# A change to a kernel

A Trainium2 kernel in Tile. Each change is traced through the code before it is run; then its result is given, and at the end why.

## The inputs

From the reference program:

~~~python
D_MODEL = 2048
BATCH = 1
SEQ = 256
DEPTH = 2
GRID_W = 64
POOL_WINDOWS = (2, 4, 8, 16)
POOL_GROUPS = 4
POOL_GROUP_W = D_MODEL // 16
POOL_W = POOL_GROUPS * POOL_GROUP_W
ATT_HEAD_DIM = 128
ATT_HEADS = (D_MODEL - POOL_W) // ATT_HEAD_DIM
ATT_KV_HEADS = 4
ATT_GROUP = ATT_HEADS // ATT_KV_HEADS
Q_W = ATT_HEADS * ATT_HEAD_DIM
KV_W = ATT_KV_HEADS * ATT_HEAD_DIM
Q_BLOCK = 128
ROPE_THETA = 10000.0
AB_IN_W = POOL_W + Q_W + 2 * KV_W
AB_OUT_W = POOL_W + Q_W
MLSTM_HEADS = 8
MLSTM_HEAD_DIM = D_MODEL // MLSTM_HEADS
MLSTM_W = MLSTM_HEADS * MLSTM_HEAD_DIM
MLSTM_CHUNK = 64
C_IN_W = 4 * MLSTM_W + 4 * MLSTM_HEADS
FORGET_BIAS = 3.0
D_FF = 5632
CONV_WIDTH = 3
NORM_EPS = 1e-6
kernel_name = "hybrid_pool_gqa_mlstm_convffn_encoder"
_drawn_inputs = setup_inputs
def setup_inputs(seed: int = 0) -> dict:
    key = jax.random.key(seed)
    ks = jax.random.split(key, 20)
    n_even = (DEPTH + 1) // 2
    n_odd = DEPTH // 2
    f32 = jnp.float32
    def dense(k, shape, fan_in):
        return jax.random.normal(k, shape, f32) * (fan_in ** -0.5)
    def gain(k, shape):
        return 1.0 + 0.02 * jax.random.normal(k, shape, f32)
    x = jax.random.normal(ks[0], (BATCH, SEQ, D_MODEL), f32)
    norm_mix = gain(ks[1], (DEPTH, D_MODEL))
    norm_ffn = gain(ks[2], (DEPTH, D_MODEL))
    w_in_ab = dense(ks[3], (n_even, D_MODEL, AB_IN_W), D_MODEL)
    pool_w = dense(ks[4], (n_even, POOL_GROUPS, POOL_GROUP_W, POOL_GROUP_W), POOL_GROUP_W)
    pool_scale = gain(ks[5], (n_even, POOL_W))
    q_norm = gain(ks[6], (n_even, ATT_HEAD_DIM))
    k_norm = gain(ks[7], (n_even, ATT_HEAD_DIM))
    w_out_ab = dense(ks[8], (n_even, AB_OUT_W, D_MODEL), AB_OUT_W)
    w_in_c = dense(ks[9], (n_odd, D_MODEL, C_IN_W), D_MODEL)
    gate_base = jnp.array([0.0, FORGET_BIAS, 0.0, FORGET_BIAS], f32)[None, :, None]
    b_gate_c = (gate_base + 0.1 * jax.random.normal(ks[10], (n_odd, 4, MLSTM_HEADS), f32)).reshape(
        n_odd, 4 * MLSTM_HEADS
    )
    h_norm_c = gain(ks[11], (n_odd, MLSTM_W))
    w_out_c = dense(ks[12], (n_odd, MLSTM_W, D_MODEL), MLSTM_W)
    w_up = dense(ks[13], (DEPTH, D_MODEL, 2 * D_FF), D_MODEL)
    conv_w = dense(ks[14], (DEPTH, CONV_WIDTH, 2 * D_FF), CONV_WIDTH)
    conv_b = 0.02 * jax.random.normal(ks[15], (DEPTH, 2 * D_FF), f32)
    w_down = dense(ks[16], (DEPTH, D_FF, D_MODEL), D_FF)
    return {
        "x": x,
        "norm_mix": norm_mix,
        "norm_ffn": norm_ffn,
        "w_in_ab": w_in_ab,
        "pool_w": pool_w,
        "pool_scale": pool_scale,
        "q_norm": q_norm,
        "k_norm": k_norm,
        "w_out_ab": w_out_ab,
        "w_in_c": w_in_c,
        "b_gate_c": b_gate_c,
        "h_norm_c": h_norm_c,
        "w_out_c": w_out_c,
        "w_up": w_up,
        "conv_w": conv_w,
        "conv_b": conv_b,
        "w_down": w_down,
    }
def setup_inputs(seed=0):
    import zlib
    import numpy as np
    out = dict(_drawn_inputs(seed))
    spreads = {}
    factors = {'pool_scale': 4.151,
     'q_norm': 8.0,
     'k_norm': 8.0,
     'h_norm_c': 23.05,
     'norm_ffn': 3.138,
     'conv_b': 3.208}
    for name, (base, spread) in spreads.items():
        noise = np.random.default_rng([zlib.crc32(name.encode()), seed]).standard_normal(out[name].shape)
        drawn = base * np.exp(spread * noise) if base else spread * noise
        out[name] = jnp.asarray(drawn.astype(out[name].dtype))
    for name, factor in factors.items():
        out[name] = (out[name] * factor).astype(out[name].dtype)
    return out
~~~

## The kernel

This version passes the check below. Parts that the changes do not touch are left out, as marked.

~~~python
from contextlib import ExitStack
import numpy as np
import concourse.bass as bass
import concourse.tile as tile
from concourse import mybir
from concourse._compat import with_exitstack
F32 = mybir.dt.float32
F32R = mybir.dt.float32r
AF = mybir.ActivationFunctionType
ALU = mybir.AluOpType
AX = mybir.AxisListType
PSUM = bass.MemoryType.PSUM
P = 128
D = 2048
S = 256
KT = D // P
GRID_W = 64
THETA = 10000.0
EPS = 1e-6
HD = 128
HEADS = 12
KVH = 4
GROUP = HEADS // KVH
WINDOWS = (2, 4, 8, 16)
MH = 8
MD = 256
DFF = 5632
FT = DFF // P
FCH = [8, 8, 8, 8, 8, 4]
CH = 8
NEG = -1.0e30
ATT_PARTS = [[4 + h for h in range(8)], [0, 1, 2, 3], [4 + h for h in range(8, 12)]]
ML_PARTS = [list(range(12)), list(range(12, 16))]
C_GAIN = 0
C_ID = 64
C_ONE = C_ID + P
C_CONV = C_ONE + P
C_PSC = C_CONV + 2 * 88 * 4
C_HN = C_PSC + 4
NC_ALL = C_HN + 16
A_QN = 0
A_COS = A_QN + 512
A_PW = A_COS + 512
A_INV = A_PW + 512
NC_ATT = A_INV + 1024
M_MSK = 0
M_BG = M_MSK + 512
NC_ML = M_BG + 32
class Stream:
    def __init__(self, nc, wpool, spool, srcs, load_ahead, split_ahead):
        self.nc, self.wpool, self.spool, self.srcs = nc, wpool, spool, srcs
        self.la, self.sa = load_ahead, split_ahead
        self.w, self.hl = {}, {}
        self.n_load = self.n_split = self.at = 0
    def _load(self):
        i = self.n_load
        w = self.wpool.tile([P, CH * P], F32, tag="w", name=f"w{i}")
        self.nc.sync.dma_start(w, self.srcs[i])
        self.w[i] = w
        self.n_load += 1
    def _split(self):
        i = self.n_split
        w = self.w.pop(i)
        hl = self.spool.tile([P, 2, CH * P], F32R, tag="hl", name=f"hl{i}")
        self.nc.scalar.copy(hl[:, 0, :], w)
        self.nc.vector.tensor_sub(hl[:, 1, :], w, hl[:, 0, :].bitcast(F32))
        self.hl[i] = hl
        self.n_split += 1
    def ahead(self, i):
        n = len(self.srcs)
        while self.n_load < min(n, i + self.la + 1):
            if self.n_load >= self.n_split + self.la - self.sa + 1:
                self._split()
            self._load()
        while self.n_split < min(n, i + self.sa + 1):
            self._split()
    def next(self):
        i = self.at
        self.ahead(i)
        self.at += 1
        return self.hl.pop(i)
@with_exitstack
def trunk(ctx: ExitStack, tc: tile.TileContext, xT, call, catt, cml, wgate, weights, out):
    nc = tc.nc
    v, a, g, pe = nc.vector, nc.scalar, nc.gpsimd, nc.tensor
    def pool(name, bufs, **kw):
        return ctx.enter_context(tc.tile_pool(name=name, bufs=bufs, **kw))
    cp = pool("const", 1)
    xp = pool("xres", 1)
    actp = pool("act", 1)
    wp = pool("wraw", 6)
    sp = pool("wsplit", 4)
    smp = pool("small", 2)
    mmp = pool("mm", 2, space=PSUM)
    psp = pool("ps", 4, space=PSUM)
    cst = cp.tile([P, NC_ALL], F32, tag="call", name="cst")
    a.dma_start(cst[:, :C_CONV], call[:, :C_CONV])
    x = xp.tile([P, KT, S], F32, tag="x", name="x")
    st = Stream(nc, wp, sp, weights, 5, 2)
    for i in range(4):
        nc.sync.dma_start(x[:, 4 * i : 4 * i + 4, :], xT[:, 4 * i : 4 * i + 4, :])
        st.n_load < 3 and st._load()
    a.dma_start(cst[:, C_CONV:], call[:, C_CONV:])
    ident = cst[:, C_ID : C_ID + P]
    ones = cst[:, C_ONE : C_ONE + P]
    def gain(n, k):
        c = C_GAIN + n * KT + k
        return cst[:, c : c + 1]
    def mm(out_, lhsT, rhs, start, stop):
        pe.matmul(out_, lhsT, rhs, start=start, stop=stop, skip_group_check=True)
    def rsqrt(ss, n, scale, name):
        t = smp.tile([P, n], F32, tag=f"rv{n}", name=f"rv_{name}")
        v.tensor_scalar(t, ss, scale, EPS, ALU.mult, ALU.add)
        y = smp.tile([P, n], F32, tag=f"ry{n}", name=f"ry_{name}")
        g.tensor_tensor(y, t, mhalf[:, :n], ALU.pow)
        e = smp.tile([P, n], F32, tag=f"re{n}", name=f"re_{name}")
        v.tensor_mul(e, y, y)
        v.tensor_mul(e, e, t)
        v.tensor_scalar(e, e, -0.5, 1.5, ALU.mult, ALU.add)
        v.tensor_mul(e, e, y)
        return e
    mhalf = cp.tile([P, 8], F32, tag="mhalf", name="mhalf")
    v.memset(mhalf, -0.5)
    class Norm:
        def __init__(self, n):
            self.n = n
            self.xx = actp.tile([P, KT, 2, S], F32R, tag="A", name=f"xx{n}")
            self.acc = smp.tile([P, S], F32, tag="acc", name=f"acc{n}")
            self.done = 0
        def add(self, k, cnt):
            n = self.n
            for j in range(k, k + cnt):
                a.activation(self.xx[:, j, 0, :], x[:, j, :], AF.Copy, scale=gain(n, j))
                v.scalar_tensor_tensor(
                    self.xx[:, j, 1, :], x[:, j, :], gain(n, j),
                    self.xx[:, j, 0, :].bitcast(F32), ALU.mult, ALU.subtract)
                if self.done == 0:
                    a.activation(self.acc, x[:, j, :], AF.Square)
                else:
                    sq = smp.tile([P, S], F32, tag="sq", name=f"sq{n}_{j}")
                    a.activation(sq, x[:, j, :], AF.Square)
                    g.tensor_add(self.acc, self.acc, sq)
                self.done += 1
        def finish(self):
            n = self.n
            pt = psp.tile([P, 512], F32, tag="ps", name=f"nps{n}")
            for t in range(2):
                mm(pt[:, t : t + 1], self.acc[:, t * P : t * P + P], ones[:, 0:1], True, True)
            self.rcol = rsqrt(pt[:, 0:2], 2, 1.0 / D, f"n{n}")
            dg = smp.tile([P, 2, P], F32, tag="sq", name=f"dg{n}")
            for t in range(2):
                v.tensor_scalar_mul(dg[:, t, :], ident, self.rcol[:, t : t + 1])
            pr = psp.tile([P, 512], F32, tag="ps", name=f"npr{n}")
            mm(pr[:, 0:S], ones, dg.rearrange("p a b -> p (a b)"), True, True)
            self.R = smp.tile([P, S], F32, tag="R", name=f"R{n}")
            v.tensor_copy(self.R, pr[:, 0:S])
    def stat_group(act, kts, name):
        ps = mmp.tile([P, 2, 2, S], F32, tag="mm", name=name)
        stat_part(ps, act, kts, True, True)
        return ps
    def stat_part(ps, act, kts, first, last):
        n = len(kts)
        hl = None
        for i, k in enumerate(kts):
            if i % 4 == 0:
                hl = st.next()
            src = act(k)
            for m in range(2):
                c = ((i % 4) * 2 + m) * P
                mm(ps[:, m].rearrange("p a b -> p (a b)"), hl[:, 0, c : c + P],
                   src.rearrange("p a b -> p (a b)"), first and i == 0, False)
                mm(ps[:, m, 1, :], hl[:, 1, c : c + P], src[:, 0, :], False, last and i == n - 1)
    def mov_group(act, name):
        ps = mmp.tile([P, 2, 512], F32, tag="mm", name=name)
        hl = None
        for k in range(KT):
            if k % 2 == 0:
                hl = st.next()
            src = act(k)
            c = (k % 2) * 512
            for t in range(2):
                xh, xl = src[:, 0, t * P : t * P + P], src[:, 1, t * P : t * P + P]
                mm(ps[:, t, :], xh, hl[:, 0, c : c + 512], k == 0, False)
                mm(ps[:, t, :], xh, hl[:, 1, c : c + 512], False, False)
                mm(ps[:, t, :], xl, hl[:, 0, c : c + 512], False, k == KT - 1)
        return ps
    def gather(tp, ps, name):
        tb = tp.tile([P, 2, S], F32, tag="tb", name=f"tb_{name}")
        a.copy(tb, ps[:, :, 1, :])
        v.tensor_add(tb, ps[:, :, 0, :], tb)
        return tb
    def bc(ap, n):
        return ap.unsqueeze(1).to_broadcast([ap.shape[0], n, ap.shape[1]])
    def out_proj(cat, norm, tp, name, parts):
        pss = [mmp.tile([P, 2, 2, S], F32, tag="mm", name=f"op{name}_{i}") for i in range(2)]
        for i, kts in enumerate(parts):
            for ps in pss:
                stat_part(ps, cat, kts, i == 0, i == len(parts) - 1)
        for d2 in range(KT // 2):
            ps = pss[d2] if d2 < 2 else stat_group(cat, sum(parts, []), f"op{name}_{d2}")
            u = gather(tp, ps, f"op{name}_{d2}")
            xs = x[:, 2 * d2 : 2 * d2 + 2, :]
            g.tensor_add(xs, xs, u)
            norm.add(2 * d2, 2)
    def attention_layer(norm, nxt):
        with ExitStack() as es:
            def lp(name, bufs):
                return es.enter_context(tc.tile_pool(name=name, bufs=bufs, reuse_waits="tile"))
            kp, tp, t1p = lp("att_c", 1), lp("att_t", 2), lp("att_1", 1)
            kc = tp.tile([P, A_PW], F32, tag="rot", name="katt")
            a.dma_start(kc, catt[:, :A_PW])
            catb = [actp.tile([P, 8, 2, S], F32R, tag=f"B{i}", name=f"cat{i}") for i in range(2)]
            def cat(k):
                return catb[k // 8][:, k % 8]
            tab = kp.tile([P, 4, 2, P], F32, tag="tab", name="tab")
            for i in range(4):
                gn = kc[:, A_QN + i * P : A_QN + (i + 1) * P]
                tr = kc[:, A_COS + (i % 2) * 2 * P : A_COS + (i % 2 + 1) * 2 * P]
                g.tensor_mul(tab[:, i], tr.rearrange("p (t d) -> p t d", t=2), bc(gn, 2))
            def block(ps, ti, dst, name):
                rot = tp.tile([P, 2, 512], F32, tag="rot", name=f"rot_{name}")
                for t in range(2):
                    q0 = tp.tile([P, 512], F32, tag="q0", name=f"q0_{name}{t}")
                    a.activation(q0, ps[:, t, :], AF.Copy, scale=norm.rcol[:, t : t + 1])
                    sq = t1p.tile([P, 512], F32, tag="qsq", name=f"qsq_{name}{t}")
                    g.tensor_mul(sq, q0, q0)
                    ss = smp.tile([P, 4], F32, tag="qss", name=f"qss_{name}{t}")
                    v.tensor_reduce(ss, sq.rearrange("p (h d) -> p h d", h=4), AX.X, ALU.add)
                    rq = rsqrt(ss, 4, 1.0 / HD, f"q{name}{t}")
                    t2 = t1p.tile([P, 512], F32, tag="qt2", name=f"qt2_{name}{t}")
                    q4 = q0.rearrange("p (h a b c) -> p h a b c", h=4, a=2, b=2)
                    o4 = t2.rearrange("p (h a b c) -> p h a b c", h=4, a=2, b=2)
                    gs = tab[:, ti + 1, t].rearrange("p (a b c) -> p a b c", a=2, b=2)
                    for b in range(2):
                        gb = gs[:, :, b, :].unsqueeze(1).to_broadcast([P, 4, 2, 32])
                        v.tensor_mul(o4[:, :, :, b, :], q4[:, :, :, 1 - b, :], gb)
                    r = rot[:, t, :]
                    g.tensor_mul(r.rearrange("p (h d) -> p h d", h=4),
                                 q0.rearrange("p (h d) -> p h d", h=4), bc(tab[:, ti, t], 4))
                    g.tensor_add(r, r, t2)
                    r4 = r.rearrange("p (h d) -> p h d", h=4)
                    v.tensor_mul(r4, r4, rq.unsqueeze(2).to_broadcast([P, 4, P]))
                for h2 in range(2):
                    tr = psp.tile([P, 2, S], F32, tag="ps", name=f"tr_{name}{h2}")
                    for h in range(2):
                        for t in range(2):
                            c = (2 * h2 + h) * P
                            pe.transpose(tr[:, h, t * P : t * P + P], rot[:, t, c : c + P], ident)
                    d = dst(h2)
                    a.copy(d[:, 0], tr)
                    v.tensor_sub(d[:, 1], tr, d[:, 0].bitcast(F32))
            def head(h, qt, hh, kt, vt):
                kv = h // GROUP
                sc = psp.tile([P, 2, S], F32, tag="ps", name=f"sc{h}")
                for t in range(2):
                    q_h = qt[:, 0, hh, t * P : t * P + P]
                    q_l = qt[:, 1, hh, t * P : t * P + P]
                    mm(sc[:, t, :], q_h, kt[:, 0, kv, :], t == 0, False)
                    mm(sc[:, t, :], q_h, kt[:, 1, kv, :], False, False)
                    mm(sc[:, t, :], q_l, kt[:, 0, kv, :], False, t == 1)
                scale = HD ** -0.5
                mx = smp.tile([P, 2], F32, tag="mx", name=f"mx{h}")
                v.tensor_reduce(mx, sc, AX.X, ALU.max)
                v.tensor_scalar_mul(mx, mx, -scale)
                pr = tp.tile([P, 2, S], F32, tag="pr", name=f"pr{h}")
                sm = smp.tile([P, 2], F32, tag="sm", name=f"sm{h}")
                for t in range(2):
                    a.activation(pr[:, t, :], sc[:, t, :], AF.Exp, bias=mx[:, t : t + 1], scale=scale,
                                 accum_out=sm[:, t : t + 1])
                v.reciprocal(sm, sm)
                for t in range(2):
                    v.tensor_scalar_mul(pr[:, t, :], pr[:, t, :], sm[:, t : t + 1])
                tr = psp.tile([P, 2, S], F32, tag="ps", name=f"ptr{h}")
                for s_ in range(2):
                    for t in range(2):
                        pe.transpose(tr[:, s_, t * P : t * P + P], pr[:, t, s_ * P : s_ * P + P], ident)
                pt = tp.tile([P, 2, 2, S], F32R, tag="pt", name=f"pt{h}")
                a.copy(pt[:, 0], tr)
                v.tensor_sub(pt[:, 1], tr, pt[:, 0].bitcast(F32))
                ov = psp.tile([P, 2, S], F32, tag="ps", name=f"ov{h}")
                for s_ in range(2):
                    v_h = vt[:, 0, s_, kv * P : kv * P + P]
                    v_l = vt[:, 1, s_, kv * P : kv * P + P]
                    mm(ov[:, 0, :], v_h, pt[:, 0, s_, :], s_ == 0, False)
                    mm(ov[:, 0, :], v_h, pt[:, 1, s_, :], False, False)
                    mm(ov[:, 0, :], v_l, pt[:, 0, s_, :], False, s_ == 1)
                c = cat(4 + h)
                a.copy(c[:, 0, :], ov[:, 0, :])
                v.tensor_sub(c[:, 1, :], ov[:, 0, :], c[:, 0, :].bitcast(F32))
            def xx(k):
                return norm.xx[:, k]
            ps = mov_group(xx, "kproj")
            norm.finish()
            kt = kp.tile([P, 2, 4, S], F32R, tag="kt", name="kt")
            block(ps, 2, lambda h2: kt[:, :, 2 * h2 : 2 * h2 + 2, :], "k")
            vt = kp.tile([P, 2, 2, 512], F32R, tag="vt", name="vt")
            for qb in range(3):
                ps = mov_group(xx, f"qproj{qb}")
                qt = [tp.tile([P, 2, 2, S], F32R, tag="qt", name=f"qt{qb}{i}") for i in range(2)]
                block(ps, 0, lambda h2: qt[h2], f"q{qb}")
                if qb == 0:
                    ps = mov_group(xx, "vproj")
                    vf = tp.tile([P, 2, 512], F32, tag="rot", name="vf")
                    for t in range(2):
                        a.activation(vf[:, t, :], ps[:, t, :], AF.Copy, scale=norm.rcol[:, t : t + 1])
                    a.copy(vt[:, 0], vf)
                    v.tensor_sub(vt[:, 1], vf, vt[:, 0].bitcast(F32))
                for hh in range(4):
                    head(qb * 4 + hh, qt[hh // 2], hh % 2, kt, vt)
            pw = tp.tile([P, 4, P], F32, tag="rot", name="pw")
            a.dma_start(pw.rearrange("p g d -> p (g d)"), catt[:, A_PW : A_PW + 512])
            inv = tp.tile([P, 4, S], F32, tag="rot", name="inv")
            a.dma_start(inv.rearrange("p g d -> p (g d)"), catt[:, A_INV:])
            for g2 in range(2):
                ps = stat_group(xx, list(range(KT)), f"pool{g2}")
                u = gather(tp, ps, f"pool{g2}")
                v.tensor_mul(u, u, bc(norm.R, 2))
                py = psp.tile([P, 2, S], F32, tag="ps", name=f"py{g2}")
                for j in range(2):
                    gi = 2 * g2 + j
                    w = WINDOWS[gi]
                    pad = tp.tile([P, S + 16], F32, tag="q0", name=f"pad{gi}")
                    v.memset(pad, 0.0)
                    v.tensor_copy(pad[:, 8 : 8 + S], u[:, j, :])
                    n, ln = 1, S + 16
                    cur = pad
                    while n < w:
                        nx = t1p.tile([P, S + 16], F32, tag=("qsq", "qt2")[n.bit_length() % 2], name=f"w{gi}_{n}")
                        ln -= n
                        v.tensor_add(nx[:, :ln], cur[:, :ln], cur[:, n : n + ln])
                        cur, n = nx, 2 * n
                    o = 8 - w // 2
                    ms = tp.tile([P, S], F32, tag="pr", name=f"ms{gi}")
                    v.tensor_mul(ms, cur[:, o : o + S], inv[:, gi])
                    v.tensor_sub(ms, ms, u[:, j, :])
                    mm(py[:, j, :], pw[:, gi, :], ms, True, True)
                    ys = tp.tile([P, S], F32, tag="pr", name=f"ys{gi}")
                    a.activation(ys, py[:, j, :], AF.Copy, scale=cst[:, C_PSC + gi : C_PSC + gi + 1])
                    c = cat(gi)
                    a.copy(c[:, 0, :], ys)
                    v.tensor_sub(c[:, 1, :], ys, c[:, 0, :].bitcast(F32))
            out_proj(cat, nxt, tp, "0", ATT_PARTS)
    def mlstm_layer(norm, nxt):
        with ExitStack() as es:
            def lp(name, bufs):
                return es.enter_context(tc.tile_pool(name=name, bufs=bufs, reuse_waits="tile"))
            kp, tp, t1p = lp("ml_c", 1), lp("ml_t", 2), lp("ml_1", 1)
            kc = kp.tile([P, NC_ML], F32, tag="kc", name="kml")
            a.dma_start(kc, cml)
            wgf = t1p.tile([P, KT, 32], F32, tag="vf", name="wgf")
            a.dma_start(wgf, wgate)
            wg = t1p.tile([P, KT, 2, 32], F32R, tag="at", name="wg")
            a.copy(wg[:, :, 0, :], wgf)
            v.tensor_sub(wg[:, :, 1, :], wgf, wg[:, :, 0, :].bitcast(F32))
            identr = kp.tile([P, P], F32R, tag="identr", name="identr")
            a.copy(identr, ident)
            catb = [actp.tile([P, 8, 2, S], F32R, tag=f"B{i}", name=f"mcat{i}") for i in range(2)]
            def cat(k):
                return catb[k // 8][:, k % 8]
            def xx(k):
                return norm.xx[:, k]
            def gates():
                ps = psp.tile([P, 2, 2, 32], F32, tag="ps", name="gps")
# ... lines 364 to 371 left out
                gb = kp.tile([P, 2, 32], F32, tag="gb", name="gb")
                a.copy(gb, ps[:, :, 1, :])
                v.tensor_add(gb, ps[:, :, 0, :], gb)
                gp = kp.tile([P, 2, 2, 40], F32, tag="gp", name="gp")
# ... lines 376 to 384 left out
                rows = psp.tile([P, 2, S], F32, tag="ps", name="rows")
# ... lines 386 to 390 left out
                Q = slice(0, 40)
                ra = t1p.tile([40, 4, S], F32, tag="vf", name="rows_a")
                rb = t1p.tile([40, 4, S], F32, tag="at", name="rows_b")
# ... lines 394 to 409 left out
                gr = kp.tile([40, 2, S], F32R, tag="gr", name="gr")
                a.copy(gr[:, 0], gg)
                v.tensor_sub(gr[:, 1], gg, gr[:, 0].bitcast(F32))
                cols = psp.tile([P, 2, 2, 40], F32, tag="ps", name="cols")
# ... lines 414 to 418 left out
                mc = kp.tile([P, 2, 8, 2, 2], F32, tag="mc", name="mc")
# ... lines 420 to 424 left out
            def scaled(ps, name, scale, hl):
                u = gather(tp, ps, name)
                v.scalar_tensor_tensor(u, u, scale, bc(norm.R, 2), ALU.mult, ALU.mult)
                if not hl:
                    return u
                r = tp.tile([P, 2, 2, S], F32R, tag=name[0] + "hl", name=f"hl_{name}")
                a.copy(r[:, 0], u)
                v.tensor_sub(r[:, 1], u, r[:, 0].bitcast(F32))
                return r
# ... lines 434 to 439 left out
            def scores(h, q, kk, gr, mc):
                G = psp.tile([P, 2, S], F32, tag="ps", name=f"G{h}")
# ... lines 442 to 446 left out
                arg = t1p.tile([P, 6 * P], F32, tag="arg", name=f"arg{h}")
# ... lines 448 to 451 left out
                qk = psp.tile([P, 2, S], F32, tag="ps", name=f"qk{h}")
# ... lines 453 to 458 left out
                den = smp.tile([P, 4], F32, tag="den", name=f"den{h}")
# ... lines 460 to 462 left out
                r = smp.tile([P, 4], F32, tag="denr", name=f"denr{h}")
# ... lines 464 to 466 left out
                A = t1p.tile([P, 2, S], F32, tag="Amat", name=f"A{h}")
# ... lines 468 to 472 left out
                tr = psp.tile([P, 2, S], F32, tag="ps", name=f"atr{h}")
# ... lines 474 to 476 left out
                at = t1p.tile([P, 2, 2, S], F32R, tag="at", name=f"at{h}")
# ... lines 478 to 480 left out
            def values(h, at, vt, hh):
                av = psp.tile([P, 2, MD], F32, tag="ps", name=f"av{h}")
# ... lines 483 to 489 left out
                ss = smp.tile([P, 2], F32, tag="hss", name=f"hss{h}")
                hn = t1p.tile([P, 2, MD], F32, tag="hn", name=f"hn{h}")
# ... lines 492 to 494 left out
                for t in range(2):
                    a.activation(hn[:, t, :], av[:, t, :], AF.Copy, scale=r[:, t : t + 1])
                return hn
            def gated(h, hn, og):
                tr = psp.tile([P, 2, S], F32, tag="ps", name=f"htr{h}")
                for e in range(2):
                    for t in range(2):
                        pe.transpose(tr[:, e, t * P : t * P + P], hn[:, t, e * P : e * P + P], ident)
                y = t1p.tile([P, 2, S], F32, tag="y", name=f"y{h}")
                for e in range(2):
                    c = C_HN + 2 * h + e
                    v.scalar_tensor_tensor(y[:, e, :], tr[:, e, :], cst[:, c : c + 1], og[:, e, :],
                                           ALU.mult, ALU.mult)
                dst = catb[h // 4][:, (2 * h) % 8 : (2 * h) % 8 + 2]
                a.copy(dst[:, :, 0, :], y)
                v.tensor_sub(dst[:, :, 1, :], y, dst[:, :, 0, :].bitcast(F32))
            gr = mc = None
            for hp in range(MH // 2):
                ps = mov_group(xx, f"mv{hp}")
                if hp == 0:
                    norm.finish()
                vf = t1p.tile([P, 2, 512], F32, tag="vf", name=f"mvf{hp}")
                for t in range(2):
                    a.activation(vf[:, t, :], ps[:, t, :], AF.Copy, scale=norm.rcol[:, t : t + 1])
                vt = t1p.tile([P, 2, 2, 512], F32R, tag="vt", name=f"mvt{hp}")
                a.copy(vt[:, 0], vf)
                v.tensor_sub(vt[:, 1], vf, vt[:, 0].bitcast(F32))
                if hp == 0:
                    gr, mc = gates()
                for hh in range(2):
                    h = 2 * hp + hh
                    q = scaled(stat_group(xx, list(range(KT)), f"mq{h}"), f"q{h}", MD ** -0.5, True)
                    kk = scaled(stat_group(xx, list(range(KT)), f"mk{h}"), f"k{h}", 1.0, True)
                    at = scores(h, q, kk, gr, mc)
                    hn = values(h, at, vt, hh)
                    o = scaled(stat_group(xx, list(range(KT)), f"mo{h}"), f"o{h}", 1.0, False)
                    og = t1p.tile([P, 2, S], F32, tag="og", name=f"og{h}")
                    a.activation(og, o, AF.Exp, scale=-1.0)
                    g.tensor_scalar_add(og, og, 1.0)
                    v.reciprocal(og, og)
                    gated(h, hn, og)
            out_proj(cat, nxt, tp, "1", ML_PARTS)
    def ffn_layer(layer, norm, nxt):
        with ExitStack() as es:
            def lp(name, bufs):
                return es.enter_context(tc.tile_pool(name=name, bufs=bufs, reuse_waits="tile"))
            tp = lp(f"ff{layer}", 2)
            def cw(tl, j):
                c = C_CONV + layer * 88 * 4 + tl * 4 + j
                return cst[:, c : c + 1]
            def xx(k):
                return norm.xx[:, k]
            def up(f, gt, i):
                ps = stat_group(xx, list(range(KT)), f"up{layer}_{f}")
                if f == 0:
                    norm.finish()
                u = gather(tp, ps, f"up{layer}_{f}")
                g.tensor_mul(u, u, bc(norm.R, 2))
                y = tp.tile([P, 2, S], F32, tag="y", name=f"y{layer}_{f}")
                for j in range(2):
                    tl = f + j * FT
                    a.activation(y[:, j, :], u[:, j, :], AF.Identity, scale=cw(tl, 1), bias=cw(tl, 3))
                    v.scalar_tensor_tensor(y[:, j, 1:S], u[:, j, 0 : S - 1], cw(tl, 0), y[:, j, 1:S],
                                           ALU.mult, ALU.add)
                    v.scalar_tensor_tensor(y[:, j, 0 : S - 1], u[:, j, 1:S], cw(tl, 2), y[:, j, 0 : S - 1],
                                           ALU.mult, ALU.add)
                s_ = tp.tile([P, S], F32, tag="silu", name=f"s{layer}_{f}")
                a.activation(s_, y[:, 0, :], AF.Silu)
                v.tensor_mul(s_, s_, y[:, 1, :])
                a.copy(gt[:, i, 0, :], s_)
                v.tensor_sub(gt[:, i, 1, :], s_, gt[:, i, 0, :].bitcast(F32))
            def down_evac(u, d0, last):
                xs = x[:, d0 : d0 + 2, :]
                if last and nxt is None:
                    v.tensor_add(xs, xs, u)
                    nc.sync.dma_start(out[:, d0 : d0 + 2, :], xs)
                    return
                g.tensor_add(xs, xs, u)
                if last:
                    nxt.add(d0, 2)
            def down(c, gt, last):
                for d2 in range(KT // 2):
                    ps = stat_group(lambda k: gt[:, k], list(range(FCH[c])), f"dn{layer}_{c}_{d2}")
                    down_evac(gather(tp, ps, f"dn{layer}_{c}_{d2}"), 2 * d2, last)
            f, gts = 0, []
            for c, n in enumerate(FCH):
                gt = actp.tile([P, 8, 2, S], F32R, tag=f"B{c % 2}", name=f"g{layer}_{c}")
                gts.append(gt)
                for i in range(n):
                    up(f, gt, i)
                    f += 1
                if c:
                    down(c - 1, gts[c - 1], False)
            down(len(FCH) - 1, gts[-1], True)
# ... lines 589 to 597 left out
def _stat(w, kts):
    k = len(kts)
    t = w.reshape(k, P, 2, P)[:, :, :, :]
    return t.reshape(k // 4, 4, P, 2, P).transpose(0, 2, 1, 3, 4).reshape(k // 4, P, CH * P)
def _mov(w):
    return w.reshape(KT // 2, 2, P, 512).transpose(0, 2, 1, 3).reshape(KT // 2, P, CH * P)
def _out_chunks(w, parts):
    t = w.reshape(KT, P, D)
    def some(kts, c):
        return _stat(t[kts][:, :, c : c + 256].reshape(len(kts) * P, 256), kts)
    out = [some(kts, c) for kts in parts for c in (0, 256)]
    return np.concatenate(out + [some(sum(parts, []), c) for c in range(512, D, 256)])
def _att_chunks(w_in, w_out):
    pool_w, q_w = 512, HEADS * HD
    cols = [pool_w + q_w, pool_w, pool_w + q_w + 512, pool_w + 512, pool_w + 1024]
    a = [_mov(w_in[:, c : c + 512]) for c in cols]
    a += [_stat(w_in[:, c : c + 256], range(KT)) for c in (0, 256)]
    return np.concatenate(a), _out_chunks(w_out, ATT_PARTS)
def _ml_chunks(w_in, w_out):
    a = []
    for hp in range(MH // 2):
        a.append(_mov(w_in[:, 2 * D + hp * 512 : 2 * D + hp * 512 + 512]))
        for h in (2 * hp, 2 * hp + 1):
            for part in (0, 1, 3):
                c = part * D + h * MD
                a.append(_stat(w_in[:, c : c + 256], range(KT)))
    return np.concatenate(a), _out_chunks(w_out, ML_PARTS)
def _up_chunks(w):
    t = w.reshape(KT // 4, 4, P, 2, FT, P)
    return np.ascontiguousarray(t.transpose(4, 0, 2, 1, 3, 5)).reshape(FT * (KT // 4), P, CH * P)
def _down_chunks(w):
    out, k0 = [], 0
    for n in FCH:
        rows = w[k0 * P : (k0 + n) * P]
        out += [_stat(rows[:, c : c + 256], range(n)) for c in range(0, D, 256)]
        k0 += n
    return np.concatenate(out)
def _ffn_order():
    seq, u, d = [], 0, 0
    for c, n in enumerate(FCH):
        seq += [("u", u + i) for i in range(4 * n)]
        u += 4 * n
        if c:
            m = FCH[c - 1] // 4 * 8
            seq += [("d", d + i) for i in range(m)]
            d += m
    m = FCH[-1] // 4 * 8
    seq += [("d", d + i) for i in range(m)]
    return seq
def _constants():
    rows = S // GRID_W
    row = np.repeat(np.arange(rows), GRID_W).astype(np.float32)
    col = np.tile(np.arange(GRID_W), rows).astype(np.float32)
    half = HD // 2
    inv = (1.0 / (np.float32(THETA) ** (np.arange(0, half, 2, dtype=np.float32) / np.float32(half)))).astype(np.float32)
# ... lines 653 to 655 left out
    sign = np.tile(np.repeat(np.array([-1.0, 1.0], np.float32), 32), 2)
# ... lines 657 to 668 left out
def kernel(**inputs):
# ... lines 670 to 674 left out
    def per_part(vec):
        return vec.reshape(-1, P).T
# ... lines 677 to 680 left out
        parts = [per_part(i["conv_w"][l, j]) for j in range(3)] + [per_part(i["conv_b"][l])]
        conv.append(np.stack(parts, axis=2).reshape(P, 88 * 4))
# ... lines 683 to 686 left out
    def rolled(vec):
        return vec.reshape(2, 2, 32)[:, ::-1].reshape(HD)
    def rep(vec):
        return np.broadcast_to(vec.reshape(1, -1), (P, vec.size))
    qn, kn = i["q_norm"][0], i["k_norm"][0]
    catt = np.concatenate(
        [rep(qn), rep(rolled(qn)), rep(kn), rep(rolled(kn)), cs,
         i["pool_w"][0].transpose(1, 0, 2).reshape(P, 512), invc], axis=1)
# ... lines 695 to 709 left out
    t = {k: nc.dram_tensor(f"in_{k}", val.shape, F32, kind="ExternalInput").ap() for k, val in arrays.items()}
    o = nc.dram_tensor("out", (P, KT, S), F32, kind="ExternalOutput").ap()
    def chunks(name):
        return [t[name][j] for j in range(arrays[name].shape[0])]
    def ffn(l):
        u, d = chunks(f"up{l}"), chunks(f"dn{l}")
        return [(u if w == "u" else d)[j] for w, j in _ffn_order()]
# ... lines 717 to 723 left out
~~~

## The check

Each version is built for the chip and then run in the instruction-level simulator with its race detector on. The run must end, and the outputs must be finite and agree with the reference within bounds. A version can fail by a data race, a semaphore race, a deadlock, NaN or inf, wrong values, a read of memory that it has not written, or a refusal by the build. The simulator fills memory that was never written with NaN and refuses most reads of bytes that still belong to an earlier tile. Tile gives a tile its slot at its first write; tiles of one tag take their slots in the order in which the code first writes them, while other ready work may be reordered; a deadlock over slots is found when the kernel is built.

## Change 1, to the kernel above

~~~diff
--- before.py
+++ after.py
@@ -79,6 +79,29 @@
         self.ahead(i)
         self.at += 1
         return self.hl.pop(i)
+class Weave:
+    def __init__(self):
+        self.t, self.q = 0.0, []
+    def add(self, gen, delay=0.0):
+        e = [self.t + delay, gen]
+        self.q.append(e)
+        return e
+    def _run(self, e):
+        try:
+            e[0] = self.t + next(e[1])
+        except StopIteration:
+            self.q.remove(e)
+    def tick(self, dt):
+        self.t += dt
+        for e in self.q:
+            if e[0] <= self.t:
+                self._run(e)
+                break
+    def until(self, done):
+        while self.q and not done():
+            e = min(self.q, key=lambda e: e[0])
+            self.t = max(self.t, e[0])
+            self._run(e)
 @with_exitstack
 def trunk(ctx: ExitStack, tc: tile.TileContext, xT, call, catt, cml, wgate, weights, out):
     nc = tc.nc
@@ -91,6 +114,7 @@
     wp = pool("wraw", 6)
     sp = pool("wsplit", 4)
     smp = pool("small", 2)
+    sm1 = pool("small1", 1)
     mmp = pool("mm", 2, space=PSUM)
     psp = pool("ps", 4, space=PSUM)
     cst = cp.tile([P, NC_ALL], F32, tag="call", name="cst")
@@ -101,6 +125,7 @@
         nc.sync.dma_start(x[:, 4 * i : 4 * i + 4, :], xT[:, 4 * i : 4 * i + 4, :])
         st.n_load < 3 and st._load()
     a.dma_start(cst[:, C_CONV:], call[:, C_CONV:])
+    wv = Weave()
     ident = cst[:, C_ID : C_ID + P]
     ones = cst[:, C_ONE : C_ONE + P]
     def gain(n, k):
@@ -125,7 +150,7 @@
         def __init__(self, n):
             self.n = n
             self.xx = actp.tile([P, KT, 2, S], F32R, tag="A", name=f"xx{n}")
-            self.acc = smp.tile([P, S], F32, tag="acc", name=f"acc{n}")
+            self.acc = sm1.tile([P, S], F32, tag="acc", name=f"acc{n}")
             self.done = 0
         def add(self, k, cnt):
             n = self.n
@@ -147,13 +172,18 @@
             for t in range(2):
                 mm(pt[:, t : t + 1], self.acc[:, t * P : t * P + P], ones[:, 0:1], True, True)
             self.rcol = rsqrt(pt[:, 0:2], 2, 1.0 / D, f"n{n}")
+            yield 2.5
             dg = smp.tile([P, 2, P], F32, tag="sq", name=f"dg{n}")
             for t in range(2):
                 v.tensor_scalar_mul(dg[:, t, :], ident, self.rcol[:, t : t + 1])
+            yield 1.0
             pr = psp.tile([P, 512], F32, tag="ps", name=f"npr{n}")
             mm(pr[:, 0:S], ones, dg.rearrange("p a b -> p (a b)"), True, True)
-            self.R = smp.tile([P, S], F32, tag="R", name=f"R{n}")
+            self.R = sm1.tile([P, S], F32, tag="R", name=f"R{n}")
             v.tensor_copy(self.R, pr[:, 0:S])
+        def finish_now(self):
+            for _ in self.finish():
+                pass
     def stat_group(act, kts, name):
         ps = mmp.tile([P, 2, 2, S], F32, tag="mm", name=name)
         stat_part(ps, act, kts, True, True)
@@ -170,6 +200,7 @@
                 mm(ps[:, m].rearrange("p a b -> p (a b)"), hl[:, 0, c : c + P],
                    src.rearrange("p a b -> p (a b)"), first and i == 0, False)
                 mm(ps[:, m, 1, :], hl[:, 1, c : c + P], src[:, 0, :], False, last and i == n - 1)
+            wv.tick(0.645)
     def mov_group(act, name):
         ps = mmp.tile([P, 2, 512], F32, tag="mm", name=name)
         hl = None
@@ -183,6 +214,7 @@
                 mm(ps[:, t, :], xh, hl[:, 0, c : c + 512], k == 0, False)
                 mm(ps[:, t, :], xh, hl[:, 1, c : c + 512], False, False)
                 mm(ps[:, t, :], xl, hl[:, 0, c : c + 512], False, k == KT - 1)
+            wv.tick(1.29)
         return ps
     def gather(tp, ps, name):
         tb = tp.tile([P, 2, S], F32, tag="tb", name=f"tb_{name}")
@@ -191,9 +223,10 @@
         return tb
     def bc(ap, n):
         return ap.unsqueeze(1).to_broadcast([ap.shape[0], n, ap.shape[1]])
-    def out_proj(cat, norm, tp, name, parts):
+    def out_proj(cat, norm, tp, name, parts, ready):
         pss = [mmp.tile([P, 2, 2, S], F32, tag="mm", name=f"op{name}_{i}") for i in range(2)]
         for i, kts in enumerate(parts):
+            ready(i)
             for ps in pss:
                 stat_part(ps, cat, kts, i == 0, i == len(parts) - 1)
         for d2 in range(KT // 2):
@@ -219,27 +252,35 @@
                 g.tensor_mul(tab[:, i], tr.rearrange("p (t d) -> p t d", t=2), bc(gn, 2))
             def block(ps, ti, dst, name):
                 rot = tp.tile([P, 2, 512], F32, tag="rot", name=f"rot_{name}")
+                ss = smp.tile([P, 8], F32, tag="qss", name=f"qss_{name}")
+                sqs = []
                 for t in range(2):
                     q0 = tp.tile([P, 512], F32, tag="q0", name=f"q0_{name}{t}")
                     a.activation(q0, ps[:, t, :], AF.Copy, scale=norm.rcol[:, t : t + 1])
-                    sq = t1p.tile([P, 512], F32, tag="qsq", name=f"qsq_{name}{t}")
-                    g.tensor_mul(sq, q0, q0)
-                    ss = smp.tile([P, 4], F32, tag="qss", name=f"qss_{name}{t}")
-                    v.tensor_reduce(ss, sq.rearrange("p (h d) -> p h d", h=4), AX.X, ALU.add)
-                    rq = rsqrt(ss, 4, 1.0 / HD, f"q{name}{t}")
-                    t2 = t1p.tile([P, 512], F32, tag="qt2", name=f"qt2_{name}{t}")
+                    for h in range(4):
+                        sq = t1p.tile([P, S + 16], F32, tag="w", name=f"qsq_{name}{t}{h}")
+                        a.activation(sq[:, :P], ps[:, t, h * P : h * P + P], AF.Square,
+                                     scale=norm.rcol[:, t : t + 1], accum_out=ss[:, 4 * t + h : 4 * t + h + 1])
+                    r = rot[:, t, :]
+                    g.tensor_mul(r.rearrange("p (h d) -> p h d", h=4),
+                                 q0.rearrange("p (h d) -> p h d", h=4), bc(tab[:, ti, t], 4))
                     q4 = q0.rearrange("p (h a b c) -> p h a b c", h=4, a=2, b=2)
+                    t2 = t1p.tile([P, 512], F32, tag=f"qt2{t}", name=f"qt2_{name}{t}")
                     o4 = t2.rearrange("p (h a b c) -> p h a b c", h=4, a=2, b=2)
                     gs = tab[:, ti + 1, t].rearrange("p (a b c) -> p a b c", a=2, b=2)
                     for b in range(2):
                         gb = gs[:, :, b, :].unsqueeze(1).to_broadcast([P, 4, 2, 32])
                         v.tensor_mul(o4[:, :, :, b, :], q4[:, :, :, 1 - b, :], gb)
-                    r = rot[:, t, :]
-                    g.tensor_mul(r.rearrange("p (h d) -> p h d", h=4),
-                                 q0.rearrange("p (h d) -> p h d", h=4), bc(tab[:, ti, t], 4))
-                    g.tensor_add(r, r, t2)
-                    r4 = r.rearrange("p (h d) -> p h d", h=4)
-                    v.tensor_mul(r4, r4, rq.unsqueeze(2).to_broadcast([P, 4, P]))
+                    sqs.append(t2)
+                yield 2.5
+                rq = rsqrt(ss, 8, 1.0 / HD, f"q{name}")
+                for t in range(2):
+                    g.tensor_add(rot[:, t, :], rot[:, t, :], sqs[t])
+                yield 5.0
+                for t in range(2):
+                    r4 = rot[:, t, :].rearrange("p (h d) -> p h d", h=4)
+                    v.tensor_mul(r4, r4, rq[:, 4 * t : 4 * t + 4].unsqueeze(2).to_broadcast([P, 4, P]))
+                yield 2.5
                 for h2 in range(2):
                     tr = psp.tile([P, 2, S], F32, tag="ps", name=f"tr_{name}{h2}")
                     for h in range(2):
@@ -249,6 +290,7 @@
                     d = dst(h2)
                     a.copy(d[:, 0], tr)
                     v.tensor_sub(d[:, 1], tr, d[:, 0].bitcast(F32))
+                    yield 1.0
             def head(h, qt, hh, kt, vt):
                 kv = h // GROUP
                 sc = psp.tile([P, 2, S], F32, tag="ps", name=f"sc{h}")
@@ -269,7 +311,8 @@
                                  accum_out=sm[:, t : t + 1])
                 v.reciprocal(sm, sm)
                 for t in range(2):
-                    v.tensor_scalar_mul(pr[:, t, :], pr[:, t, :], sm[:, t : t + 1])
+                    a.activation(pr[:, t, :], pr[:, t, :], AF.Copy, scale=sm[:, t : t + 1])
+                yield 5.0
                 tr = psp.tile([P, 2, S], F32, tag="ps", name=f"ptr{h}")
                 for s_ in range(2):
                     for t in range(2):
@@ -277,6 +320,9 @@
                 pt = tp.tile([P, 2, 2, S], F32R, tag="pt", name=f"pt{h}")
                 a.copy(pt[:, 0], tr)
                 v.tensor_sub(pt[:, 1], tr, pt[:, 0].bitcast(F32))
+                yield 3.5
+                while "v" not in done:
+                    yield 1.0
                 ov = psp.tile([P, 2, S], F32, tag="ps", name=f"ov{h}")
                 for s_ in range(2):
                     v_h = vt[:, 0, s_, kv * P : kv * P + P]
@@ -287,59 +333,80 @@
                 c = cat(4 + h)
                 a.copy(c[:, 0, :], ov[:, 0, :])
                 v.tensor_sub(c[:, 1, :], ov[:, 0, :], c[:, 0, :].bitcast(F32))
+                done.add(h)
             def xx(k):
                 return norm.xx[:, k]
-            ps = mov_group(xx, "kproj")
-            norm.finish()
+            done = set()
             kt = kp.tile([P, 2, 4, S], F32R, tag="kt", name="kt")
-            block(ps, 2, lambda h2: kt[:, :, 2 * h2 : 2 * h2 + 2, :], "k")
             vt = kp.tile([P, 2, 2, 512], F32R, tag="vt", name="vt")
-            for qb in range(3):
-                ps = mov_group(xx, f"qproj{qb}")
+            def k_block(ps):
+                fin = norm.finish()
+                yield next(fin)
+                yield from block(ps, 2, lambda h2: kt[:, :, 2 * h2 : 2 * h2 + 2, :], "k")
+                yield from fin
+            def q_block(ps, qb, gap):
                 qt = [tp.tile([P, 2, 2, S], F32R, tag="qt", name=f"qt{qb}{i}") for i in range(2)]
-                block(ps, 0, lambda h2: qt[h2], f"q{qb}")
-                if qb == 0:
-                    ps = mov_group(xx, "vproj")
-                    vf = tp.tile([P, 2, 512], F32, tag="rot", name="vf")
-                    for t in range(2):
-                        a.activation(vf[:, t, :], ps[:, t, :], AF.Copy, scale=norm.rcol[:, t : t + 1])
-                    a.copy(vt[:, 0], vf)
-                    v.tensor_sub(vt[:, 1], vf, vt[:, 0].bitcast(F32))
+                yield from block(ps, 0, lambda h2: qt[h2], f"q{qb}")
                 for hh in range(4):
-                    head(qb * 4 + hh, qt[hh // 2], hh % 2, kt, vt)
+                    wv.add(head(qb * 4 + hh, qt[hh // 2], hh % 2, kt, vt), gap * hh)
+            def pool_group(ps, g2):
+                u = gather(tp, ps, f"pool{g2}")
+                v.tensor_mul(u, u, bc(norm.R, 2))
+                yield 0.6
+                mss = []
+                for j in range(2):
+                    gi = 2 * g2 + j
+                    w = WINDOWS[gi]
+                    eng = (v, g)[gi == 2]
+                    pad = tp.tile([P, S + 16], F32, tag="q0", name=f"pad{gi}")
+                    g.memset(pad, 0.0)
+                    g.tensor_copy(pad[:, 8 : 8 + S], u[:, j, :])
+                    n, ln = 1, S + 16
+                    cur = pad
+                    while n < w:
+                        nx = t1p.tile([P, S + 16], F32, tag=("w", f"qt2{j}")[n.bit_length() % 2],
+                                      name=f"w{gi}_{n}")
+                        ln -= n
+                        eng.tensor_add(nx[:, :ln], cur[:, :ln], cur[:, n : n + ln])
+                        cur, n = nx, 2 * n
+                    o = 8 - w // 2
+                    ms = tp.tile([P, S], F32, tag="pr", name=f"ms{gi}")
+                    eng.tensor_mul(ms, cur[:, o : o + S], inv[:, gi])
+                    eng.tensor_sub(ms, ms, u[:, j, :])
+                    mss.append(ms)
+                    yield 1.0
+                yield 3.0
+                py = psp.tile([P, 2, S], F32, tag="ps", name=f"py{g2}")
+                for j in range(2):
+                    gi = 2 * g2 + j
+                    mm(py[:, j, :], pw[:, gi, :], mss[j], True, True)
+                    ys = tp.tile([P, S], F32, tag="pr", name=f"ys{gi}")
+                    a.activation(ys, py[:, j, :], AF.Copy, scale=cst[:, C_PSC + gi : C_PSC + gi + 1])
+                    c = cat(gi)
+                    a.copy(c[:, 0, :], ys)
+                    v.tensor_sub(c[:, 1, :], ys, c[:, 0, :].bitcast(F32))
+                done.add(f"pool{g2}")
+            wv.add(k_block(mov_group(xx, "kproj")), 1.0)
+            wv.add(q_block(mov_group(xx, "qproj0"), 0, 5.5))
+            ps = mov_group(xx, "vproj")
+            vf = tp.tile([P, 2, 512], F32, tag="rot", name="vf")
+            for t in range(2):
+                a.activation(vf[:, t, :], ps[:, t, :], AF.Copy, scale=norm.rcol[:, t : t + 1])
+            a.copy(vt[:, 0], vf)
+            v.tensor_sub(vt[:, 1], vf, vt[:, 0].bitcast(F32))
+            done.add("v")
+            for qb in (1, 2):
+                wv.add(q_block(mov_group(xx, f"qproj{qb}"), qb, (5.5, 4.5)[qb - 1]))
             pw = tp.tile([P, 4, P], F32, tag="rot", name="pw")
             a.dma_start(pw.rearrange("p g d -> p (g d)"), catt[:, A_PW : A_PW + 512])
             inv = tp.tile([P, 4, S], F32, tag="rot", name="inv")
             a.dma_start(inv.rearrange("p g d -> p (g d)"), catt[:, A_INV:])
             for g2 in range(2):
-                ps = stat_group(xx, list(range(KT)), f"pool{g2}")
-                u = gather(tp, ps, f"pool{g2}")
-                v.tensor_mul(u, u, bc(norm.R, 2))
-                py = psp.tile([P, 2, S], F32, tag="ps", name=f"py{g2}")
-                for j in range(2):
-                    gi = 2 * g2 + j
-                    w = WINDOWS[gi]
-                    pad = tp.tile([P, S + 16], F32, tag="q0", name=f"pad{gi}")
-                    v.memset(pad, 0.0)
-                    v.tensor_copy(pad[:, 8 : 8 + S], u[:, j, :])
-                    n, ln = 1, S + 16
-                    cur = pad
-                    while n < w:
-                        nx = t1p.tile([P, S + 16], F32, tag=("qsq", "qt2")[n.bit_length() % 2], name=f"w{gi}_{n}")
-                        ln -= n
-                        v.tensor_add(nx[:, :ln], cur[:, :ln], cur[:, n : n + ln])
-                        cur, n = nx, 2 * n
-                    o = 8 - w // 2
-                    ms = tp.tile([P, S], F32, tag="pr", name=f"ms{gi}")
-                    v.tensor_mul(ms, cur[:, o : o + S], inv[:, gi])
-                    v.tensor_sub(ms, ms, u[:, j, :])
-                    mm(py[:, j, :], pw[:, gi, :], ms, True, True)
-                    ys = tp.tile([P, S], F32, tag="pr", name=f"ys{gi}")
-                    a.activation(ys, py[:, j, :], AF.Copy, scale=cst[:, C_PSC + gi : C_PSC + gi + 1])
-                    c = cat(gi)
-                    a.copy(c[:, 0, :], ys)
-                    v.tensor_sub(c[:, 1, :], ys, c[:, 0, :].bitcast(F32))
-            out_proj(cat, nxt, tp, "0", ATT_PARTS)
+                wv.add(pool_group(stat_group(xx, list(range(KT)), f"pool{g2}"), g2))
+            need = [set(range(8)), {"pool0", "pool1"}, set(range(8, 12))]
+            def ready(i):
+                wv.until(lambda: need[i] <= done)
+            out_proj(cat, nxt, tp, "0", ATT_PARTS, ready)
     def mlstm_layer(norm, nxt):
         with ExitStack() as es:
             def lp(name, bufs):
@@ -512,7 +579,7 @@
             for hp in range(MH // 2):
                 ps = mov_group(xx, f"mv{hp}")
                 if hp == 0:
-                    norm.finish()
+                    norm.finish_now()
                 vf = t1p.tile([P, 2, 512], F32, tag="vf", name=f"mvf{hp}")
                 for t in range(2):
                     a.activation(vf[:, t, :], ps[:, t, :], AF.Copy, scale=norm.rcol[:, t : t + 1])
@@ -533,7 +600,7 @@
                     g.tensor_scalar_add(og, og, 1.0)
                     v.reciprocal(og, og)
                     gated(h, hn, og)
-            out_proj(cat, nxt, tp, "1", ML_PARTS)
+            out_proj(cat, nxt, tp, "1", ML_PARTS, lambda i: None)
     def ffn_layer(layer, norm, nxt):
         with ExitStack() as es:
             def lp(name, bufs):
@@ -547,7 +614,7 @@
             def up(f, gt, i):
                 ps = stat_group(xx, list(range(KT)), f"up{layer}_{f}")
                 if f == 0:
-                    norm.finish()
+                    norm.finish_now()
                 u = gather(tp, ps, f"up{layer}_{f}")
                 g.tensor_mul(u, u, bc(norm.R, 2))
                 y = tp.tile([P, 2, S], F32, tag="y", name=f"y{layer}_{f}")
~~~

### Trace

1. The diff, in order.
 - `Weave`: a build-time queue of generators. `tick` runs the first listed entry that is due, one per call; `until` drains the queue.
 - New pool `small1` (1 buffer) takes `acc` and `R`.
 - `finish` becomes a generator; `finish_now` drains it.
 - `stat_part` ticks 0.645 per k, `mov_group` 1.29 per k.
 - `out_proj` takes `ready(i)`.
 - `block`: sums of squares go to ACT with `accum_out` into `ss` [P,8]; tags `w`, `qt20`, `qt21` replace `qsq`, `qt2`; four phases.
 - `head`: normalisation moves to ACT, with yields and a spin on `"v"`.
 - `k_block`, `q_block` and `pool_group` are queued; pad work moves to GpSimd; `pw` and `inv` (tag `rot`) are loaded in the main line.
 - The mLSTM and FFN call `finish_now` and pass an empty `ready`.

2. Small operand checks. `rsqrt(ss, 8, ...)` reads `mhalf[:, :8]`, and `mhalf` is [P, 8] and fully memset. The four `accum_out` columns `4 * t + h` for t = 0, 1 cover all 8 of `ss` before `rsqrt` reads them. `g.memset(pad, 0.0)`, `g.tensor_copy` and the `eng` adds touch SBUF only, as the Trainium skill's PSUM page requires of GpSimd. `Square` reads PSUM on ACT, which is legal. All are closed by these lines.

3. Space, per partition. Removed: `qsq` 2048, `qt2` 2048, and one copy each of `acc` and `R`, 2048. Added: `w` 1088, `qt20` and `qt21` 4096, and under 200 bytes of small tags. 5384 against 6144 is a net decrease, so no space question remains.

4. Single `acc` and `R`. `acc1` is first written by `nxt.add` inside `out_proj`, long after `norm.finish` has read `acc0` in its matmuls. `R0` is last read in `v.tensor_mul(u, u, bc(norm.R, 2))`; the next `R` is written in the mLSTM. Is `norm.R` set before `pool_group` uses it? `k_block` ends with `yield from fin`, which writes it; step 5 dates that.

5. The queue run by hand.
 - kproj: 16 ticks on an empty queue, t = 20.64. `k_block` is added with delay 1.0, due 21.64.
 - qproj0, ticks 21.93 to 41.28: `k_block` runs at 21.93 (rcol), 24.51 (first phase), 27.09, 32.25, 34.83, 36.12, 37.41 (dg), and 38.70 (R, end). `R` and `kt` are therefore written before `q_block` 0 is queued.
 - vproj, to 61.92: `q_block` 0 runs at 42.57, 45.15, 50.31, 52.89, 54.18 and 55.47, the last adding heads 0 to 3, due 55.47, 60.97, 66.47, 71.97. Head 0 starts at 56.76 and writes `pt` at 61.92.
 - Main line: `vf`, `vt`, `done.add("v")`.
 - qproj1, to 82.56: heads 0, 1 and 2 finish at 65.79, 72.24 and 77.40; head 3 stands due 83.48.
 - `q_block` 1 is added at 82.56.

6. qproj2, ticks 83.85 to 103.20. Head 3 ends at 83.85. `q_block` 1 runs at 85.14 (writes `rot_q1`), 87.72, 92.88, 95.46, 96.75 and 98.04, adding heads 4 to 7. Head 4 starts at 99.33. `ps` for qproj2 is complete at 103.20, and `wv.add(q_block(...), ...)` only queues `q_block` 2. Nothing of it has executed, because a generator body starts at its first `next`.

7. The main line then runs at once, with no tick between: `pw = tp.tile([P, 4, P], F32, tag="rot", name="pw")` and its `a.dma_start`, then `inv = tp.tile([P, 4, S], F32, tag="rot", name="inv")` and its DMA. The next tick is inside `stat_group(..., "pool0")`: 103.845 runs head 5, 104.49 runs head 4, and 105.135 runs `q_block` 2, whose `g.tensor_mul(r...)` is the first write of `rot_q2`.
 The first writes of tag `rot` are thus `katt, rot_k, rot_q0, vf, rot_q1, pw, inv, rot_q2`. Before the change, all of block q2 stood ahead of `pw`.

8. Question: can `rot_q2` get a slot? `tp` is `lp("att_t", 2)`, so `rot` has two slots. `pw` takes the one `vf` leaves and `inv` the one `rot_q1` leaves; both can be had. `rot_q2` must then wait for `pw` or `inv` to be released, that is, for the last reader of either. `pw` is last read by `mm(py[:, j, :], pw[:, gi, :], mss[j], True, True)` with g2 = 1, j = 1. `inv` is last read by `eng.tensor_mul(ms, cur[:, o : o + S], inv[:, gi])` with gi = 3. Both lie in `pool_group` 1.

9. Does `pool_group` 1 depend on `rot_q2`? By data alone, no: it reads `u`, `pw`, `inv` and `norm.R`. A scheduler that reorders ready work could run it early, so its slots decide.
 `pad` has tag `q0`, two buffers in `tp`. `q_block` 2 starts at 105.135 and writes `q0_q20` and `q0_q21` there, while `pool_group` 0 is only added after the sixteenth tick of pool0, at 113.52. The order on `q0` is therefore `q0_q20, q0_q21, pad0, pad1, pad2, pad3`.

10. When is `q0_q20` released? Its readers are `v.tensor_mul(o4..., q4..., gb)` into `qt20`, which is free to run, and `g.tensor_mul(r..., q0..., bc(tab[:, ti, t], 4))`, which writes `rot_q2`. The second cannot issue before `rot_q2` has its slot. `q0_q21` is read in the same way into `rot[:, 1, :]`, the same tile. So both `q0` slots stay held.

11. The circle: `rot_q2` waits for `pw` or `inv`; each is released only after `pool_group` 1 has used `pad3`; `pad3` waits behind `pad0` for a `q0` slot; both slots are held by `q0_q20` and `q0_q21`; and those wait for the write of `rot_q2`. No input value enters it, and reordering ready work cannot break it, since first writes within one tag keep code order.

12. Could another tick order save it? `q_block` 2 cannot start before its `wv.add`, and both DMAs follow that call without a tick, so `pw` and `inv` always precede `rot_q2`. For pads to precede `q0_q20`, `q_block` 2 would have to miss all sixteen ticks of pool0; it is due at 103.20 and runs on the third.

13. Remaining places. Tag `qt`: `qt20` waits for heads 4 and 5, which need no `rot` slot. Tag `w` has one buffer, but each tile's last access stands before the next is written. `until` ends, since every head and each `pool_group` adds itself to `done`. The parts left out (gates, scores, values) are called as before.

14. Forecast. One fault stands, and it holds on every schedule: the slot circle between tags `rot` and `q0`, created by loading `pw` and `inv` ahead of the deferred `q_block` 2. It should be met when the kernel is built, before any value is computed. No other race or bad read was found that would come earlier.

Verdict before the run: it deadlocks (chance of passing: 5 in 100).

### Result

The version deadlocked.

~~~text
DeadlockException: Deadlock detected!
Tile rot_q2_1296 (needed by I-1308, InstTensorTensor from kernel.py::265) is waiting for a slot of tag 'rot' of pool 'att_t' (bufs=2); all of that tag's slots are held by inv_1249, pw_1247.
Tile pad0_1516 (needed by I-1517, InstMemset from kernel.py::362) is waiting for a slot of tag 'q0' of pool 'att_t' (bufs=2); all of that tag's slots are held by q0_q20_1298, q0_q21_1312.
Tile hl54_1871 (needed by I-1872, InstTensorCopy from kernel.py::65) is waiting for a slot of tag 'hl' of pool 'wsplit' (bufs=4); all of that tag's slots are held by hl49_1610, hl51_1729, hl52_1775, hl53_1816.
Tile w60_1958 (needed by I-1959, InstDMACopy from kernel.py::58) is waiting for a slot of tag 'w' of pool 'wraw' (bufs=6); all of that tag's slots are held by w54_1727, w55_1773, w56_1814, w57_1869, w58_1890, w59_1937.
If the tiles on a line above must be live at the same time, raise bufs= for their tag or give some of them another tag.
  line 785, in kernel: with tile.TileContext(nc, schedule_with_timeline_sim=True) as tc:
~~~

## Trying a fix

Step 11 found this circle: `rot_q2` waits behind `inv` and `pw`, `pad0` behind `q0_q20` and `q0_q21`; the `hl54` and `w60` lines follow. A repair must make `rot_q2` precede both loads; moving them after pool0's ticks needs no extra space.

~~~diff
--- before.py
+++ after.py
@@ -398,10 +398,12 @@
             for qb in (1, 2):
                 wv.add(q_block(mov_group(xx, f"qproj{qb}"), qb, (5.5, 4.5)[qb - 1]))
-            pw = tp.tile([P, 4, P], F32, tag="rot", name="pw")
-            a.dma_start(pw.rearrange("p g d -> p (g d)"), catt[:, A_PW : A_PW + 512])
-            inv = tp.tile([P, 4, S], F32, tag="rot", name="inv")
-            a.dma_start(inv.rearrange("p g d -> p (g d)"), catt[:, A_INV:])
             for g2 in range(2):
-                wv.add(pool_group(stat_group(xx, list(range(KT)), f"pool{g2}"), g2))
+                ps = stat_group(xx, list(range(KT)), f"pool{g2}")
+                if g2 == 0:
+                    pw = tp.tile([P, 4, P], F32, tag="rot", name="pw")
+                    a.dma_start(pw.rearrange("p g d -> p (g d)"), catt[:, A_PW : A_PW + 512])
+                    inv = tp.tile([P, 4, S], F32, tag="rot", name="inv")
+                    a.dma_start(inv.rearrange("p g d -> p (g d)"), catt[:, A_INV:])
+                wv.add(pool_group(ps, g2))
             need = [set(range(8)), {"pool0", "pool1"}, set(range(8, 12))]
             def ready(i):
~~~

At 105.135 `rot_q2` is written; both loads come after 113.52 and before `pool_group` 0 is queued. `inv` then waits only for block q2's transposes, which need neither load. The new risk is a hidden circle between `pr` and `ps`: the order pr7, ms0, ms1, pr8, ys0, ys1, pr9, ms2, ms3, pr10 was followed, and `ptr7`, `py0`, `ptr8`, `ptr9` and `py1` each find a slot. Space is unchanged; values are the remaining doubt. Chance of passing: 84 in 100.

The patched version passed the check.

The patched version's build confirms that no slot circle remains, and its run, in the simulator and not on a chip, that the values agree. The patch cures the fault by moving the two loads; it gives up issuing the two loads ahead of pool0's ticks, and the weaving stays. "must make `rot_q2` precede both loads" is too strong: `rot_q2` ahead of `inv` alone would leave it a slot that its transposes free, and separate tags for `pw` and `inv`, given room, would also break the circle. No other place needs mending.

## Why change 1 failed

The deciding rule, given with the check, is that tiles of one tag are first written in code order. For a deferred generator, that is the order in which its phases run, not the order of the `wv.add` calls. In the passing kernel the straight-line code ran the whole of block q2 before the `pw` lines, so the transposes that free its tile stood ahead of both loads.

On a chip. The build stops while the instructions are being ordered, so no program exists and nothing reaches a chip.

The trace in hindsight. The forecast was right. Steps 7 to 11 decided it, and they hold. The tick times in steps 5, 6 and 7, recounted, agree with the code, and so do the space sum in step 3 and the sixteen ticks in step 12. Two remarks in step 1 are wrong, with no effect on the forecast: only the mLSTM passes an empty `ready`, since the FFN does not call `out_proj`, and `until` stops as soon as `done()` holds, so it need not drain the queue. Step 4's "the next `R` is written in the mLSTM" rests on the left-out lines that call the layers; `up` also calls `norm.finish_now()`, so the feed-forward part may come first. Its conclusion needs only a later layer. The failing run does not settle the remaining doubts in step 13, but the patched version's pass does so for the simulator. The trace named no second fault, and none showed in the patched version.

To carry over. When straight-line code becomes deferred generators, list the first writes of each shared tag in the new emission order, and check that the tiles written earlier do not fill all slots of a tag while each of them is released only by work that a later tile of the same tag holds up.
